# A change to a kernel

A Trainium2 kernel in Tile. Each change is traced through the code before it is run; then its result is given, and at the end why.

## The inputs

From the reference program:

~~~python
D_MODEL = 1024
BATCH = 1
SEQ = 256
DEPTH = 2
N_A_LAYERS = DEPTH // 2
N_B_LAYERS = DEPTH - N_A_LAYERS
MEM_TOKENS = 256
D_FF = 2816
HEAD_DIM = 64
MEM_HEADS = 4
MEM_WIDTH = MEM_HEADS * HEAD_DIM
MLSTM_HEADS = 4
MLSTM_HEAD_DIM = 192
MLSTM_WIDTH = MLSTM_HEADS * MLSTM_HEAD_DIM
MLSTM_CHUNK = 128
CONV_WIDTH = 4
DILATED_GROUPS = ((128, 1), (512, 4), (2048, 16))
HEADS_PER_GROUP = 4
N_DIL_HEADS = HEADS_PER_GROUP * len(DILATED_GROUPS)
DIL_WIDTH = N_DIL_HEADS * HEAD_DIM
A_IN_WIDTH = 4 * MLSTM_WIDTH + 2 * MLSTM_HEADS + MEM_WIDTH
B_IN_WIDTH = DIL_WIDTH + MEM_WIDTH
NUM_BUCKETS = 32
MAX_DISTANCE = 2048
RMS_EPS = 1e-6
NEG_INF = -1e30
ATTN_SCALE = HEAD_DIM ** -0.5
kernel_name = 'yoco_mlstm_dilated_macaron_hybrid'
_drawn_inputs = setup_inputs
def setup_inputs(seed: int = 0) -> dict:
    key = jax.random.key(seed)
    ks = iter(jax.random.split(key, 40))
    nrm = lambda shape, scale: jax.random.normal(next(ks), shape, jnp.float32) * scale
    gain = lambda shape: 1.0 + nrm(shape, 0.02)
    D, F = D_MODEL, D_FF
    return {
        'x': nrm((BATCH, SEQ, D), 1.0),
        'mem': nrm((BATCH, MEM_TOKENS, D), 1.0),
        'ffn1_norm': gain((DEPTH, D)),
        'ffn1_w_gate': nrm((DEPTH, D, F), D ** -0.5),
        'ffn1_w_up': nrm((DEPTH, D, F), D ** -0.5),
        'ffn1_w_down': nrm((DEPTH, F, D), F ** -0.5),
        'ffn2_norm': gain((DEPTH, D)),
        'ffn2_w_gate': nrm((DEPTH, D, F), D ** -0.5),
        'ffn2_w_up': nrm((DEPTH, D, F), D ** -0.5),
        'ffn2_w_down': nrm((DEPTH, F, D), F ** -0.5),
        'mix_norm': gain((DEPTH, D)),
        'mem_norm': gain((DEPTH, D)),
        'w_mem_kv': nrm((DEPTH, D, 2 * MEM_WIDTH), D ** -0.5),
        'mem_q_norm': gain((DEPTH, HEAD_DIM)),
        'mem_k_norm': gain((DEPTH, HEAD_DIM)),
        'a_w_in': nrm((N_A_LAYERS, D, A_IN_WIDTH), D ** -0.5),
        'a_conv': nrm((N_A_LAYERS, CONV_WIDTH, 2 * MLSTM_WIDTH), CONV_WIDTH ** -0.5),
        'a_gate_bias': jnp.concatenate([nrm((N_A_LAYERS, MLSTM_HEADS), 0.1),
                                        3.0 + nrm((N_A_LAYERS, MLSTM_HEADS), 0.5)], axis=-1),
        'a_h_norm': gain((N_A_LAYERS, MLSTM_HEADS, MLSTM_HEAD_DIM)),
        'a_w_out': nrm((N_A_LAYERS, MLSTM_WIDTH + MEM_WIDTH, D), (MLSTM_WIDTH + MEM_WIDTH) ** -0.5),
        'b_w_q': nrm((N_B_LAYERS, D, B_IN_WIDTH), D ** -0.5),
        'b_q_norm': gain((N_B_LAYERS, HEAD_DIM)),
        'b_w_out': nrm((N_B_LAYERS, DIL_WIDTH + MEM_WIDTH, D), (DIL_WIDTH + MEM_WIDTH) ** -0.5),
        'kv_norm': gain((D,)),
        'w_kv': nrm((D, 2 * DIL_WIDTH), D ** -0.5),
        'kv_k_norm': gain((HEAD_DIM,)),
        'rel_bias': nrm((NUM_BUCKETS, N_DIL_HEADS), 0.3),
    }
def setup_inputs(seed=0):
    import zlib
    import numpy as np
    out = dict(_drawn_inputs(seed))
    spreads = {}
    factors = {'ffn1_norm': 4.447,
     'ffn2_norm': 5.416,
     'mix_norm': 3.933,
     'mem_norm': 8.0,
     'mem_q_norm': 8.0,
     'mem_k_norm': 8.0,
     'a_h_norm': 6.461,
     'b_q_norm': 8.0,
     'kv_norm': 8.0,
     'kv_k_norm': 8.0,
     'rel_bias': 2.822}
    for name, (base, spread) in spreads.items():
        noise = np.random.default_rng([zlib.crc32(name.encode()), seed]).standard_normal(out[name].shape)
        drawn = base * np.exp(spread * noise) if base else spread * noise
        out[name] = __import__('jax').numpy.asarray(drawn.astype(out[name].dtype))
    for name, factor in factors.items():
        out[name] = (out[name] * factor).astype(out[name].dtype)
    return out
~~~

## The kernel

This version passes the check below. Parts that the changes do not touch are left out, as marked.

~~~python
from contextlib import ExitStack
import numpy as np
import concourse.bass as bass
import concourse.tile as tile
from concourse import mybir
F32 = mybir.dt.float32
F32R = mybir.dt.float32r
BF16 = mybir.dt.bfloat16
AF = mybir.ActivationFunctionType
ALU = mybir.AluOpType
AX = mybir.AxisListType
PSUM = bass.MemoryType.PSUM
DRAM = bass.MemoryType.DRAM
P = 128
D = 1024
NK = D // P
# ... lines 17 to 24 left out
RING = 8
RAW = 6
AHEAD = 3
SLACK = 0.8
# ... lines 29 to 34 stand in the diff
TAIL = 3
A_ORDER = (6, 7, 0, 1, 2, 3, 4, 5)
B_ORDER = (0, 2, 4, 6, 7, 1, 3, 5)
def _stream():
    units = []
    def proj(key, name, index, cols, each):
        k = 0
        while k < NK:
            n = min(each, NK - k)
            width = n * sum(b - a for _, a, b in cols)
            units.append((key + (k,), (name, index, cols, k, n), width))
# ... lines 46 to 51 left out
    def memory(layer):
        for m in range(2):
            units.append((("memT", layer, m), ("memT", None, None, m, 1), D))
        single(("mkv", layer), "w_mem_kv", layer, 0, 512, 2)
    def ffn(layer, which):
        g, u, d = (f"ffn{which}_w_{s}" for s in ("gate", "up", "down"))
        def gu(b):
            lo, hi = b * FB, (b + 1) * FB
            proj(("gu", layer, which, b), None, layer, ((g, lo, hi), (u, lo, hi)), 2)
        def dn(b):
            for c in range(2):
                rows = "turned" if turned(layer, which, b) else None
                units.append((("dn", layer, which, b, c), (d, layer, rows, 2 * b + c, 1), D))
        gu(0)
        for b in range(1, NB - 1):
            gu(b)
            if (layer, which, b) in MEMORY:
                memory(MEMORY[layer, which, b])
            if b > 1:
                dn(b - 2)
        gu(NB - 1)
        for b in range(NB - 3, NB):
            dn(b)
    ffn(0, 1)
    single(("a", "gq"), "a_gq", None, 0, 264, 3)
    for key, lo in (("q0", 0), ("k0", MW), ("v0", 2 * MW),
                    ("q1", 384), ("k1", MW + 384), ("v1", 2 * MW + 384),
# ... lines 79 to 81 left out
    ffn(0, 2)
    for b in range(3):
        single(("kv", b), "w_kv", None, b * 512, (b + 1) * 512, 2)
    ffn(1, 1)
# ... lines 86 to 90 left out
def _pack(units, w):
    parts = []
    for _, src, _ in units:
# ... lines 94 to 102 left out
        for cname, lo, hi in cols:
            a = w[cname][index] if index is not None else w[cname]
            pieces.append(a[k * P:(k + n) * P, lo:hi].reshape(n, P, hi - lo))
        parts.append(np.concatenate(pieces, axis=2).transpose(1, 0, 2).reshape(-1))
    return np.concatenate(parts)
def _bucket(dist):
    max_exact = 16
    d_f = np.maximum(dist, 1).astype(np.float32)
    large = max_exact + (np.log(d_f / np.float32(max_exact)) / np.float32(np.log(2048 / max_exact))
                         * np.float32(16)).astype(np.int32)
    large = np.minimum(large, 31)
    return np.where(dist < max_exact, dist, large)
def _consts():
# ... lines 116 to 124 stand in the diff
    mask = np.zeros((P, 384), np.float32)
# ... lines 126 to 132 stand in the diff
    a[-1] = [-step, n]
    return bass.AP(ap.tensor, ap.offset + (n - 1) * step, a)
class _Model:
    COST = {"scalar": (0.03, 0.9e-3), "vector": (0.07, 1.04e-3), "gpsimd": (0.24, 0.8e-3)}
# ... lines 137 to 146 left out
        self.banks = set()
        self.table = None
        self.latest = 0.0
        self.window, self.columns, self.fast = 0, 0.0, False
# ... lines 151 to 153 left out
        lo = ap.offset % a[0][0] if a[0][0] else ap.offset
        hi = lo + 1
# ... lines 156 to 161 left out
    def ready(self, ap, write=False, engine=None):
        name, lo, hi = self.span(ap)
# ... lines 164 to 167 left out
    def lag(self, before, engine, written=True):
# ... lines 169 to 172 left out
        name, lo, hi = self.span(ap)
# ... lines 174 to 178 left out
    def tile(self, key, bufs, t, bank=False):
        held = self.slots.setdefault(key, [])
        base = 0.0
        if len(held) >= bufs:
            old = held.pop(0)
            b, marks = self.marks.pop(old, (0.0, ()))
            base = max([b] + [m[2] + 0.2 for m in marks])
        held.append(t.tensor.name)
        if bank:
            self.banks.add(t.tensor.name)
        self.marks[t.tensor.name] = (base, [])
    def free(self, key, bufs):
        held = self.slots.get(key, [])
# ... lines 192 to 197 left out
        at = max([self.ready(a, False, "tensor") for a in ins] +
                 [self.ready(a, True, "tensor") for a in outs] + [self.clock["tensor"]])
# ... lines 200 to 205 left out
    def run(self, engine, cost, outs, ins, delay=0.0):
        at = max([self.ready(a, False, engine) for a in ins] +
                 [self.ready(a, True, engine) for a in outs] + [0.0])
# ... lines 209 to 219 left out
        self.model, self.name, self.engine = model, name, engine
# ... lines 221 to 255 left out
        self.model, self.pool, self.bufs, self.bank = model, pool, bufs, bank
    def tile(self, shape, dtype, tag=None, bufs=None, name=None):
        kw = {k: v for k, v in (("tag", tag), ("bufs", bufs)) if v is not None}
        t = self.pool.tile(shape, dtype, name=name, **kw)
        self.model.tile((id(self), tag or name), bufs or self.bufs, t[:], self.bank)
        return t
# ... lines 262 to 270 left out
class _Kernel:
    def __init__(self, tc, ctx, io, out, units):
        self.model = _Model()
        self.tc, self.nc, self.io, self.out = tc, _Engines(self.model, tc.nc), io, out
# ... lines 275 to 277 left out
        self.offset = []
        off = 0
        for _, src, width in units:
            self.offset.append(off)
            off += P * width
        self.tiles = {}
# ... lines 284 to 291 left out
        self.bank = 0
        self.holder = [None, None]
        def pool(name, bufs=1, **kw):
            return self.pool(ctx, name, bufs, **kw)
        self.const = pool("const")
        self.keep = pool("keep")
        self.rawp = pool("raw", RAW)
        self.ring = pool("ring", RING)
        self.work = pool("work", 2)
        self.small = pool("small", 8)
        self.mm = pool("mm", 2, space=PSUM)
        self.tp = pool("tp", 2, space=PSUM)
        self.acc = pool("acc", 4, space=PSUM)
        self.dram = pool("dram", space=DRAM)
        self.banks = {"tp": self.tp, "acc": self.acc}
        self.held = {"tp": 0, "acc": 0}
    def pool(self, ctx, name, bufs=1, **kw):
# ... lines 309 to 313 left out
    def spawn(self, steps):
        c = _Chain(steps, self.now)
        self.side.append(c)
        return c
# ... lines 318 to 347 left out
    def finish(self, *chains):
        for c in chains:
            while c is not None and not c.done:
                e = self.earliest() if not self.nested else c
                self.step(c if c.ready <= e.ready else e)
    def wait(self, *chains):
        for c in chains:
            while not c.done:
                self.model.latest = max(self.model.latest, c.ready + 0.01)
                yield
# ... lines 358 to 367 stand in the diff
            if t <= max(self.now, waited):
                break
            waited = t
            self.model.latest = max(self.model.latest, t)
# ... lines 372 to 379 stand in the diff
        raw = self.rawp.tile([P, 1024], F32, tag="raw", name=f"raw{i}")
        o = self.offset[i]
        src = self.io["wts"][o:o + P * width].rearrange("(p w) -> p w", p=P)
        for s in self.parts(i):
            self.nc.sync.dma_start(raw[:, s], src[:, s])
        self.raw[i] = raw
    def parts(self, i):
        n = self.units[i][2]
        return [slice(0, n // 2), slice(n // 2, n)] if i == 0 else [slice(0, n)]
    def emit_unit(self):
        i, self.next = self.next, self.next + 1
        key, _, width = self.units[i]
        hi = self.ring.tile([P, 1024], F32R, tag="hi", name=f"hi{i}")
        lo = self.ring.tile([P, 1024], F32R, tag="lo", name=f"lo{i}")
# ... lines 394 to 411 left out
        self.tiles[i] = (hi, lo, c)
# ... lines 413 to 426 left out
        at = max(model.ready(self.raw[i][:, :self.units[i][2]]),
                 model.free((id(self.ring), "hi"), RING), model.free((id(self.ring), "lo"), RING))
# ... lines 429 to 436 left out
        hi, lo, chain = self.tiles[i]
# ... lines 438 to 446 left out
    def matmul(self, out, lhsT, rhs, start, stop):
        self.pe.matmul(out, lhsT=lhsT, rhs=rhs, start=start, stop=stop)
        n = out.free_size()
        columns = n if lhsT.dtype == F32R else 4 * n
        self.model.product(columns, max(columns, 4 * lhsT.free_size()) if columns > n else n,
                           lhsT.partition_size(), [out], [lhsT, rhs])
    def transpose(self, out, in_, ident):
        self.pe.transpose(out, in_, ident)
        self.model.product(2 * P, 2 * P, P, [out], [in_])
# ... lines 456 to 465 left out
    def rpow(self, ss, n, scale):
# ... lines 467 to 469 left out
        nc.gpsimd.tensor_scalar(e[:, :n], ss, scale, EPS, ALU.mult, ALU.add)
        nc.gpsimd.tensor_tensor(r[:, :n], e[:, :n], self.mhalf[:, :n], ALU.pow)
        return r
    def rms(self, src, out, later=LATER):
        nc = self.nc
        yield from self.when(src)
        yield later
        ss = self.small.tile([P, 2], F32, tag="ss", name="ss")
        for h in range(2):
            junk = self.work.tile([P, 512], BF16, tag="junk", name="junk")
            nc.scalar.activation(junk, src[:, h * 512:(h + 1) * 512], AF.Square, scale=1.0 / 32.0,
                                 accum_out=ss[:, h:h + 1])
# ... lines 482 to 492 stand in the diff
            yield from self.split(hi[:, s, :], lo[:, s, :], ps[:, :len(chunks), :])
            self.leave("tp")
            return
        for j, c in enumerate(chunks):
            nc.scalar.activation(hi[:, c, :], ps[:, j, :], AF.Copy, scale=gain[:, c:c + 1])
            if j == 0:
                yield
        for j, c in enumerate(chunks):
# ... lines 501 to 512 stand in the diff
            yield from self.wait(self.normed[t][0])
# ... lines 514 to 524 stand in the diff
        return after
    def head_norm(self, src, n, out, rstd):
        nc = self.nc
        sq = self.work.tile([P, 512], F32, tag="sq", name="sq")
        nc.scalar.activation(sq[:, :n * 64], src, AF.Square, scale=rstd)
        nc.vector.tensor_scalar(out, src, rstd, None, ALU.mult)
        yield FREE
        ss = self.small.tile([P, 8], F32, tag="hss", name="hss")
        nc.vector.tensor_reduce(ss[:, :n], sq[:, :n * 64].rearrange("p (h e) -> p h e", e=64),
                                AX.X, ALU.add)
# ... lines 535 to 552 left out
            mt = self.work.tile([P, D], F32, tag="mem", name="mt")
# ... lines 554 to 579 left out
        self.bank = 1 - b
        ps = self.bank_of(b, str(key[0]))
# ... lines 582 to 585 left out
    def opening(self, ps, key):
        nc = self.nc
        self.xT = [self.xt_tiles(t) for t in range(2)]
        gain = self.gains[0]
# ... lines 590 to 630 left out
    def ffn(self, layer, which, after, memory=None):
        with ExitStack() as ctx:
            self.ffn_in(layer, which, after, memory, self.pool(ctx, f"ffn{layer}{which}"))
    def ffn_in(self, layer, which, after, memory, fp):
        nc = self.nc
        acc, chains, hT, blocks, made = [], {}, {}, {}, {}
        def activated(ps, t, out):
            yield from self.wait(self.stats[t])
            rstd = self.rstd[t]
            sil = self.work.tile([P, FB], F32, tag="ta", bufs=4, name="sil")
# ... lines 641 to 646 left out
                h = self.work.tile([P, FB], F32, tag="ta", bufs=4, name="h")
# ... lines 648 to 660 left out
                h = self.work.tile([P, FB], F32, tag="ta", bufs=4, name="h")
# ... lines 662 to 667 left out
        def placed(b, before):
            yield from self.wait(*before)
# ... lines 670 to 691 left out
        def dn(b, t):
            if len(acc) == t:
                self.freed_bank(*[made[t, i] for i in range(2)])
                acc.append([self.acc.tile([P, 512], F32, tag="acc", name=f"acc{t}{h}")
                            for h in range(2)])
            self.finish(chains.pop((b, t)))
            parts = hT.pop((b, t))
            last = b == NB - 1
            pairs = [(c, h) for h in range(2) for c in range(2)] if last else \
                    [(c, h) for c in range(2) for h in range(2)]
            for n, (c, h) in enumerate(pairs):
                wh, wl = self.get("dn", layer, which, b, c)
                self.until(max(self.model.ready(a) for a in (wl, parts[c][1])))
                f = slice(h * 512, (h + 1) * 512)
                self.mm3(acc[t][h], parts[c], (wh[:, f], wl[:, f]),
                         b == 0 and c == 0, last and c == 1)
                if last and n % 2:
                    nc.vector.scalar_tensor_tensor(self.x[t][:, f], acc[t][h], 0.5, self.x[t][:, f],
                                                   ALU.mult, ALU.add)
                    after(t, h)
                if h == 1:
                    self.release("dn", layer, which, b, c)
                self.tick()
        for b in range(NB - 1):
            if (layer, which, b) == (0, 1, 0):
                ps = [self.acc.tile([P, 512], F32, tag="acc", name="gups") for _ in range(2)]
                self.opening(ps, ("gu", 0, 1, 0))
                for t in range(2):
                    follow(0, t, self.spawn(hidden(0, t)(ps[t])))
                continue
            if (layer, which, b) == (0, 1, 1):
                ps = [self.acc.tile([P, 512], F32, tag="acc", name="gups") for _ in range(2)]
                self.both(ps, ("gu", 0, 1, 1))
                for t in range(2):
                    follow(1, t, self.spawn(hidden(1, t)(ps[t])))
            else:
                for t in range(2):
                    gu(b, t)
            if (layer, which, b) in MEMORY:
                memory()
            if 1 < b < NB - 1:
                for t in range(2):
                    dn(b - 2, t)
        gu(NB - 1, 0)
        dn(NB - 3, 0)
        gu(NB - 1, 1)
        dn(NB - 2, 0)
        dn(NB - 1, 0)
        for b in range(NB - 3, NB):
            dn(b, 1)
    def memory_kv(self, layer, pool):
# ... lines 743 to 745 left out
        mk = self.mk[layer]
        chains = []
        def keys(m):
            def steps(ps):
                kn = self.work.tile([P, 512], F32, tag="kn", name="kn")
                yield from self.wait(self.mem_stats[m])
# ... lines 752 to 761 left out
        ps, xT = [], []
        for k in range(0, NK, 2):
            for m in range(2):
# ... lines 765 to 771 left out
                for j in range(2):
                    s = slice(j * 512, (j + 1) * 512)
                    self.mm3(ps[m], (hi[:, k + j, :], lo[:, k + j, :]), (wh[:, s], wl[:, s]),
                             k + j == 0, k + j == NK - 1)
                self.release("mkv", layer, k)
                if k + 2 == NK:
                    self.release("memT", layer, m)
                    self.holder[m] = self.spawn(keys(m)(ps[m]))
                    chains.append(self.holder[m])
                self.tick()
        return kmT, vm, chains
    def memory_attn(self, qT, rq, mem, dst):
        nc = self.nc
        kmT, vm, chains = mem
        yield from self.wait(*chains)
# ... lines 787 to 798 stand in the diff
            yield
            both = self.work.tile([P, 2, 512], F32, tag="mem", name="mp")
            p = both[:, 0, :].rearrange("p (c m) -> p c m", c=2)
            pT = both[:, 1, :].rearrange("p (b t) -> p b t", b=4)
            den = self.small.tile([P, 2], F32, tag="den", name="den")
            for c in range(2):
                nc.scalar.activation(p[:, c, :], ps[:, c, :], AF.Exp, bias=nm[:, c:c + 1],
                                     scale=rq[:, j, c:c + 1], accum_out=den[:, c:c + 1])
            self.leave("acc")
# ... lines 808 to 814 stand in the diff
                    self.transpose(tp[:, 2 * c + m, :], p[:, c, m * P:(m + 1) * P], self.ident)
# ... lines 816 to 822 stand in the diff
            for m in range(2):
# ... lines 824 to 830 stand in the diff
    def out_part(self, key, t, acc, haT, order, chunks, after=None):
        nc = self.nc
        last = chunks[-1] == order[-1]
        pairs = [(c, h) for c in chunks for h in range(2)]
        if last:
            pairs = pairs[:-2 * TAIL] + [(c, h) for h in range(2) for c in chunks[-TAIL:]]
        for c, h in pairs:
            wh, wl = self.get(key, c)
            self.until(max(self.model.ready(a) for a in (wl, haT[c][1])))
            f = slice(h * 512, (h + 1) * 512)
            self.mm3(acc[h], haT[c], (wh[:, f], wl[:, f]),
# ... lines 842 to 850 left out
    def mixer_a(self, after):
        nc, io = self.nc, self.io
        with ExitStack() as ctx:
            mp = self.pool(ctx, "ma")
# ... lines 855 to 861 left out
            nc.sync.dma_start(hgain, bass.AP(hg.tensor, hg.offset, [[0, P], [1, MW]]))
            mq, mem = self.mq[0], self.mem
            vx = mp.tile([P, 2, 4, DK + 1], F32, name="vx")
            nc.gpsimd.memset(vx[:, :, :, DK:DK + 1], 1.0)
            qT = [mp.tile([P, 3, 256], F32, name=f"qT{i}") for i in range(2)]
            kT = [mp.tile([P, 3, 256], F32, name=f"kT{i}") for i in range(2)]
            qmT = [mp.tile([P, 2, P], F32, name=f"qmT{t}") for t in range(2)]
            rq = [mp.tile([P, 4], F32, name=f"rqa{t}") for t in range(2)]
            haM = [[mp.tile([P, 2, P], F32R, name=f"ham{t}{i}") for i in range(2)]
                   for t in range(2)]
            g = mp.tile([P, 2, 8], F32, name="g")
            ab = mp.tile([P, 2, 4], F32, name="ab")
# ... lines 874 to 879 stand in the diff
            def query(t):
                def steps(ps):
                    yield from self.wait(self.stats[t])
                    rstd = self.rstd[t]
                    nc.vector.scalar_tensor_tensor(g[:, t, :], ps[:, 256:264], rstd, gbias,
                                                   ALU.mult, ALU.add)
                    qn = self.work.tile([P, 512], F32, tag="kn", name="qn")
                    yield from self.query_rms(ps[:, :256], 4, qn[:, :256], rq[t], rstd)
                    yield
                    tp = yield from self.psum("tp", [P, 4, P], "tpq")
                    for c in range(2):
                        self.transpose(tp[:, c, :], qn[:, c * P:(c + 1) * P], self.ident)
# ... lines 892 to 895 left out
            def gates():
# ... lines 897 to 901 left out
                nc.scalar.activation(ab, ab, AF.Ln, bias=1.0)
                yield
                nc.vector.tensor_tensor(nlf, nlf, ab, ALU.add)
                yield
                pu = yield from self.psum("acc", [P, 512], "pu")
                self.matmul(pu[0:4, 0:P], nlf[:, 0, :], self.tri, True, False)
                self.matmul(pu[0:4, 0:P], g[:, 0, 0:4], self.ident, False, True)
                self.matmul(pu[0:4, P:2 * P], nlf[:, 0, :], self.ones, True, False)
                self.matmul(pu[0:4, P:2 * P], nlf[:, 1, :], self.tri, False, False)
                self.matmul(pu[0:4, P:2 * P], g[:, 1, 0:4], self.ident, False, True)
                nc.vector.tensor_copy(uT, pu[0:4, :256])
# ... lines 913 to 918 stand in the diff
                    for a, o in ((uT, 0), (ncg, 4)):
                        self.transpose(tpu[:, 8 * t + o:8 * t + o + 4], a[:, t * P:(t + 1) * P],
                                       self.ident[0:4, 0:4])
                nc.vector.tensor_copy(uc, tpu[:, :16].rearrange("p (t c) -> p t c", t=2))
                self.leave("tp")
                nc.vector.tensor_tensor(em, uc[:, :, 0:4], g[:, :, 0:4], ALU.subtract)
                nc.vector.tensor_tensor(em, em, uc[:, :, 4:8], ALU.add)
                yield
                nc.scalar.activation(em, em, AF.Exp)
            def conv(pre, base, dst):
                yield from self.when(*pre)
# ... lines 930 to 945 left out
            def qk(name, base, dst, between=lambda t: None):
                pre = []
                def copy(t):
                    def steps(ps):
                        pr = self.work.tile([P, 384], F32, tag="ta", bufs=4, name="pre")
                        nc.scalar.activation(pr, ps[:, :384], AF.Copy, scale=self.rstd[t])
                        pre.append(pr)
                        yield
                    return steps
# ... lines 955 to 958 left out
                return self.spawn(conv(pre, base, dst))
            def vproj(pair):
                def copy(t):
                    def steps(ps):
                        nc.scalar.activation(vx[:, t, 2 * pair:2 * pair + 2, 0:DK],
                                             ps[:, :384].rearrange("p (h e) -> p h e", h=2),
                                             AF.Copy, scale=self.rstd[t])
                        yield
                    return steps
                for t in range(2):
                    c = self.block(t, ("a", f"v{pair}"), 384, 2, copy(t))
# ... lines 970 to 984 stand in the diff
                    nc.gpsimd.affine_select(e[:, s], e[:, s], pattern=[[1, P]],
                                            compare_op=ALU.is_ge, fill=0.0, base=0,
                                            channel_multiplier=-1)
                yield
                yield from self.wait(*wait)
                yield from self.when(kT[pair], qT[pair], e)
                ps = yield from self.psum("acc", [P, 512], "sc")
                parts = ((0, slice(0, P)), (1, slice(0, 64))) if j == 0 else \
                        ((1, slice(64, P)), (2, slice(0, P)))
                for cols, s, t in ((slice(0, 256), slice(0, P), slice(0, 256)),
                                   (slice(256, 384), slice(P, 256), slice(P, 256))):
# ... lines 996 to 1009 left out
                den = self.small.tile([P, 2], F32, tag="dn", name="dn")
# ... lines 1011 to 1031 left out
            def heads(pair, wait):
                return [self.spawn(head(2 * pair + j, wait)) for j in range(2)]
            def oproj(pair, wait, ts):
                def gated(t):
                    def steps(ps):
                        sg = self.work.tile([P, 384], F32, tag="ta", bufs=4, name="sg")
                        nc.scalar.activation(sg, ps[:, :384], AF.Sigmoid, scale=self.rstd[t])
                        yield from self.wait(*wait)
# ... lines 1040 to 1044 left out
            def turned(t, parts):
                for chunks, waits in parts:
                    yield from self.wait(*waits)
# ... lines 1048 to 1051 left out
            def remember(t):
                yield from self.wait(*memory_chains[:t])
# ... lines 1054 to 1059 left out
            waits = [qk("q0", 0, qT[0], first_block), qk("k0", 6, kT[0])]
# ... lines 1061 to 1065 left out
            waits = [qk("q1", 3, qT[1]), qk("k1", 9, kT[1])]
# ... lines 1067 to 1072 left out
            for t in range(2):
                gated1 = oproj(1, chains1, [t])[0]
                tiles = self.xt_tiles(t)
# ... lines 1076 to 1080 left out
            acc = [[self.acc.tile([P, 512], F32, tag="acc", name=f"oacc{t}{h}") for h in range(2)]
# ... lines 1082 to 1085 left out
            for t in range(2):
                self.finish(rest[t])
                self.out_part("ao", t, acc[t], haT[t], A_ORDER, A_ORDER[5:], after)
    def shared_kv(self, again):
        nc, io = self.nc, self.io
        kp = self.shared
        self.kT = kp.tile([P, 6, 256], F32, name="kTs")
        self.v = kp.tile([P, 2, MW], F32, name="vs")
        self.bias = kp.tile([P, 12, 256], F32, name="bias")
        rel = kp.tile([32, 12], F32, name="rel")
        kg = self.kg
# ... lines 1097 to 1105 stand in the diff
            rr = self.work.tile([12, 384], F32, tag="ta", bufs=4, name="rr")
            nc.vector.tensor_tensor(rr, pb[0:12, :384], mask, ALU.add)
            self.leave("tp")
            diag = self.dram.tile([12, 384], F32, name="diag")
            nc.sync.dma_start(diag, rr)
            nc.sync.dma_start(self.bias,
                              bass.AP(diag.tensor, diag.offset, [[1, P], [384, 12], [1, 256]]))
        def taken(b, t):
            nk = (8, 4, 0)[b]
            def steps(ps):
                yield from self.wait(self.stats[t])
# ... lines 1117 to 1138 left out
    def mixer_b(self, after):
        nc, io = self.nc, self.io
        with ExitStack() as ctx:
            mp = self.pool(ctx, "mb")
            qg, mq = self.qg, self.mq[1]
            qT = [mp.tile([P, NK, P], F32, name=f"qTb{t}") for t in range(2)]
            rq = [mp.tile([P, 16], F32, name=f"rqb{t}") for t in range(2)]
            haT = [None, None]
            def query(b, t):
                def steps(ps):
                    qn = self.work.tile([P, 512], F32, tag="kn", name="qn")
                    yield from self.wait(self.stats[t])
                    rstd = self.rstd[t]
                    yield from self.query_rms(ps, 8, qn, rq[t][:, 8 * b:8 * b + 8], rstd)
                    yield
                    tp = yield from self.psum("tp", [P, 4, P], "tpq")
                    for c in range(4):
                        self.transpose(tp[:, c, :], qn[:, c * P:(c + 1) * P], self.ident)
                    if b == 0:
                        nc.scalar.activation(qT[t][:, 0:4, :], tp, AF.Copy, scale=qg)
                    else:
                        nc.scalar.activation(qT[t][:, 4:6, :], tp[:, 0:2, :], AF.Copy, scale=qg)
# ... lines 1161 to 1193 stand in the diff
                den = self.small.tile([P, 1], F32, tag="denb", name="denb")
                nc.scalar.activation(s, s, AF.Exp, bias=nm, accum_out=den)
# ... lines 1196 to 1202 stand in the diff
                    for q, (g, i) in enumerate(blocks[lo:lo + 3]):
                        self.transpose(tp[:, q, :], s[:, g, i * P:(i + 1) * P], self.ident)
                    yield
                    pt = self.work.tile([P, 3, P], F32, tag=("hh", "hl")[j % 2], bufs=5, name="pTb")
                    nc.scalar.copy(pt, tp[:, :3, :])
                    self.leave("tp")
                    pT += [pt[:, q, :] for q in range(3)]
            def values(t, p, lanes, pT, before):
                yield from self.wait(*lanes, *before)
                yield from self.when(pT[0][-1], pT[1][-1])
                ns = t + 1
                po = yield from self.psum("acc", [P, 4, P], "po")
                for g in range(3):
                    for i in range(ns):
                        for j in range(2):
                            h = 4 * g + 2 * p + j
                            self.matmul(po[j * 64:(j + 1) * 64, g, :],
                                        self.v[:, i, h * 64:(h + 1) * 64], pT[j][g * ns + i],
                                        i == 0, i == ns - 1)
                yield
                yield from self.split(*(a[:, p:p + 5:2, :] for a in haT[t]), po[:, :3, :])
                self.leave("acc")
            def remember(t, queries, before):
                yield from self.wait(*queries, *before)
                yield from self.memory_attn([qT[t][:, 6 + c, :] for c in range(2)],
                                            rq[t][:, 12:16], self.mem,
                                            lambda: [a[:, 6:8, :] for a in haT[t]])
            lanes, pairs, memory = [[], []], [[], []], [None, None]
            def attention(t):
# ... lines 1232 to 1243 stand in the diff
                chunks = [tuple(a[:, c, :] for a in haT[t]) for c in range(NK)]
                acc = [pool.tile([P, 512], F32, tag=tag, name=f"oacc{t}{h}") for h in range(2)]
                self.finish(pairs[t][0])
                self.out_part("bo", t, acc, chunks, B_ORDER, B_ORDER[:3])
                self.finish(memory[t])
                self.out_part("bo", t, acc, chunks, B_ORDER, B_ORDER[3:5])
                self.finish(pairs[t][1])
                self.out_part("bo", t, acc, chunks, B_ORDER, B_ORDER[5:], after)
# ... lines 1252 to 1254 left out
            out(0, self.mm, "mm")
            out(1, self.mm, "mm")
    def run(self, stop=None):
        nc, io = self.nc, self.io
# ... lines 1259 to 1265 stand in the diff
        nc.vector.memset(warm, 0.0)
        ps = self.tp.tile([P, 512], F32, tag="tp", name="warm")
        for _ in range(WARM):
            self.pe.matmul(ps, lhsT=warm[:, :P], rhs=warm, start=True, stop=True)
        g = self.const.tile([P, 78], F32, name="gains")
        self.gains = [g[:, i * NK:(i + 1) * NK] for i in range(9)]
        heads = [g[:, 72 + i:73 + i] for i in range(6)]
        self.mk, self.mq, self.kg, self.qg = heads[0:2], heads[2:4], heads[4], heads[5]
        self.xraw = [self.work.tile([P, 4, 2 * P], F32, tag="mem", name="xraw") for _ in range(2)]
        def load_xT(q):
            nc.sync.dma_start(self.xraw[q // 2][:, 2 * (q % 2):2 * (q % 2) + 2, :], io["xT"][q])
        def load_x(t):
            self.x.append(self.keep.tile([P, D], F32, name=f"x{t}"))
            nc.sync.dma_start(self.x[t], io["x"][0, t * P:(t + 1) * P, :])
            self.rstd[t] = self.keep.tile([P, 1], F32, tag=f"rstd{t}", bufs=2, name="rstd")
        nc.scalar.dma_start(g, io["gains"])
        table = self.const.tile([P, 1], F32, name="table")
# ... lines 1283 to 1286 left out
        self.load_unit()
        c = self.const.tile([P, 384], F32, name="consts")
        self.ident, self.tri, self.ones = (c[:, i * P:(i + 1) * P] for i in range(3))
        load_x(0)
# ... lines 1291 to 1298 stand in the diff
        then = self.then
        def memory(layer, pool):
            if layer == 0:
                self.memory_stats()
            self.mem = self.memory_kv(layer, pool)
        with ExitStack() as ctx:
            pool = self.pool(ctx, "memory")
            self.ffn(0, 1, store if stop == 1 else then(1), lambda: memory(0, pool))
            if stop == 1:
                return
            self.mixer_a(store if stop == 2 else then(2))
        if stop == 2:
# ... lines 1311 to 1317 stand in the diff
            self.ffn(1, 1, store if stop == 4 else then(5), lambda: memory(1, self.shared))
            if stop == 4:
                return
            self.mixer_b(store if stop == 5 else then(6))
        if stop == 5:
            return
        self.ffn(1, 2, store)
_PLAIN = ["x", "mem", "a_gate_bias", "a_h_norm", "rel_bias"]
def _arrays(inputs):
    w = {k: np.asarray(v) for k, v in inputs.items()}
# ... lines 1328 to 1345 left out
def _program(tc, units, io, out, stop=None):
# ... lines 1347 to 1349 left out
def kernel(**inputs):
# ... lines 1351 to 1354 left out
    io = {k: nc.dram_tensor(f"in_{k}", a.shape, mybir.dt.from_np(a.dtype), kind="ExternalInput").ap()
# ... lines 1356 to 1361 left out
~~~

## The check

Each version is built for the chip and then run in the instruction-level simulator with its race detector on. The run must end, and the outputs must be finite and agree with the reference within bounds. A version can fail by a data race, a semaphore race, a deadlock, NaN or inf, wrong values, a read of memory that it has not written, or a refusal by the build. The simulator fills memory that was never written with NaN and refuses most reads of bytes that still belong to an earlier tile. Tile gives a tile its slot at its first write; tiles of one tag take their slots in the order in which the code first writes them, while other ready work may be reordered; a deadlock over slots is found when the kernel is built. The race detector takes semaphore waits and drains, with what follows from them, as order. Queue order serves between TensorE's matmuls and transposes, except in the row-tile case below; on another engine it does not order a compute instruction's write after an earlier compute instruction's read, whatever the distance. It also counts as data races, when nothing orders them, two engines on one PSUM bank and 32-partition quadrant, reads included; two matmuls from different row tiles of one tiling mode into one bank and quadrant; and two Pool instructions in which different Q7 cores both read or both write the same 16 partitions, the cores being counted from each operand's start partition. A wait on an engine's compute instruction covers its earlier compute instructions. Most reads of SBUF or PSUM bytes last written under another tensor's name are refused, padding included.

## Change 1, to the kernel above

~~~diff
--- before.py
+++ after.py
@@ -29,6 +29,7 @@
 LATER = 1.5
 EARLY = 0.0
 WARM = 9
+PAUSE = 1.0
 def turned(layer, which, b):
     return b < NB - 1 and ((layer, which) != (0, 1) or b > 1)
 MEMORY = {(0, 1, 4): 0, (1, 1, 4): 1}
@@ -116,9 +117,6 @@
     ident = np.eye(P, dtype=np.float32)
     tri = np.triu(np.ones((P, P), np.float32))
     ones = np.ones((P, P), np.float32)
-    sel = np.zeros((P, 4, P), np.float32)
-    for h in range(4):
-        sel[h, h] = 1.0
     d = np.arange(384) - 127
     hot = np.zeros((P, 384), np.float32)
     hot[_bucket(np.maximum(d, 0)), np.arange(384)] = 1.0
@@ -126,7 +124,7 @@
     for h in range(12):
         window, dil = GROUPS[h // 4]
         mask[h] = np.where((d >= 0) & (d <= window) & (d % dil == 0), 0.0, NEG)
-    return np.concatenate([ident, tri, ones, sel.reshape(P, 512), hot, mask], axis=1)
+    return np.concatenate([ident, tri, ones, hot, mask], axis=1)
 def _rev(ap):
     a = [list(e) for e in ap.ap]
     step, n = a[-1]
@@ -358,10 +356,10 @@
     def when(self, *aps):
         self.model.latest = max([self.model.latest] + [self.model.ready(a) for a in aps])
         yield
-    def psum(self, pool, shape, name):
+    def psum(self, pool, shape, name, reserved=False):
         p, waited = self.banks[pool], 0.0
         while True:
-            if self.held[pool] >= p.bufs:
+            if self.held[pool] >= p.bufs and not reserved:
                 yield 0.05
                 continue
             t = self.model.free((id(p), pool), p.bufs) - EARLY
@@ -372,8 +370,17 @@
             yield
         self.held[pool] += 1
         return p.tile(shape, F32, tag=pool, name=name)
-    def leave(self, pool):
-        self.held[pool] -= 1
+    def psums(self, n, shape, name):
+        while self.held["acc"] + n > self.acc.bufs:
+            yield 0.05
+        self.held["acc"] += n
+        tiles = []
+        for _ in range(n):
+            tiles.append((yield from self.psum("acc", shape, name, True)))
+            self.held["acc"] -= 1
+        return tiles
+    def leave(self, pool, n=1):
+        self.held[pool] -= n
     def load_unit(self):
         i, self.loaded = self.loaded, self.loaded + 1
         width = self.units[i][2]
@@ -482,11 +489,14 @@
         yield
         nc.gpsimd.tensor_scalar(out, ss[:, 0:1], ss[:, 1:2], EPS, ALU.add, ALU.add)
         nc.gpsimd.tensor_tensor(out, out, self.mhalf[:, 0:1], ALU.pow)
-    def transposed(self, src, hi, lo, chunks, gain=None):
+    def transposed(self, src, hi, lo, chunks, gain=None, kept=None, old=False):
         nc = self.nc
-        ps = yield from self.psum("tp", [P, 4, P], "tps")
-        for j, c in enumerate(chunks):
-            self.transpose(ps[:, j, :], src[:, c * P:(c + 1) * P], self.ident)
+        if old:
+            ps = kept[:, chunks[0]:chunks[-1] + 1, :]
+        else:
+            ps = yield from self.psum("tp", [P, 4, P], "tps")
+            for j, c in enumerate(chunks):
+                self.transpose(ps[:, j, :], src[:, c * P:(c + 1) * P], self.ident)
         yield
         if gain is None:
             s = slice(chunks[0], chunks[-1] + 1)
@@ -501,12 +511,15 @@
             g = gain[:, c:c + 1]
             nc.vector.scalar_tensor_tensor(lo[:, c, :], ps[:, j, :], g, hi[:, c, :].bitcast(F32),
                                            ALU.mult, ALU.subtract)
-        self.leave("tp")
+        if kept is not None and not old:
+            nc.scalar.copy(kept[:, chunks[0]:chunks[-1] + 1, :], ps)
+        if not old:
+            self.leave("tp")
     def xt_tiles(self, t):
         hi = self.keep.tile([P, NK, P], F32R, tag=f"xh{t}", name=f"xh{t}")
         lo = self.keep.tile([P, NK, P], F32R, tag=f"xl{t}", name=f"xl{t}")
         return hi, lo
-    def norm(self, t, h, gain, later):
+    def norm(self, t, h, gain, later, keep, old):
         if h == 0:
             self.xT[t] = self.xt_tiles(t)
         else:
@@ -514,11 +527,14 @@
         yield from self.when(self.x[t][:, h * 512:(h + 1) * 512])
         if later:
             yield later
-        yield from self.transposed(self.x[t], *self.xT[t], [4 * h + j for j in range(4)], gain)
-    def then(self, gain, old=False, later=0.0):
+        if keep and h == 0:
+            self.kept[t] = self.work.tile([P, NK, P], F32, tag="mem", name="xr")
+        yield from self.transposed(self.x[t], *self.xT[t], [4 * h + j for j in range(4)], gain,
+                                   self.kept[t] if keep or old else None, old)
+    def then(self, gain, old=False, keep=False, later=0.0):
         def after(t, h):
             self.normed[t] = self.normed[t][:1] if h else []
-            self.normed[t].append(self.spawn(self.norm(t, h, self.gains[gain], t * later)))
+            self.normed[t].append(self.spawn(self.norm(t, h, self.gains[gain], t * later, keep, old)))
             if h and not old:
                 self.rstd[t] = self.keep.tile([P, 1], F32, tag=f"rstd{t}", bufs=2, name="rstd")
                 self.stats[t] = self.spawn(self.rms(self.x[t], self.rstd[t], LATER + later))
@@ -787,12 +803,13 @@
         yield from self.when(kmT, vm, *qT)
         rq = rq.rearrange("p (c j) -> p j c", j=2)
         turned = []
-        for j in range(2):
-            r = slice(j * 64, (j + 1) * 64)
-            ps = yield from self.psum("acc", [P, 2, 256], "ms")
-            for c in range(2):
+        scores = yield from self.psums(2, [P, 2, 256], "ms")
+        for c in range(2):
+            for j, ps in enumerate(scores):
+                r = slice(j * 64, (j + 1) * 64)
                 self.matmul(ps[:, c, :], qT[c][r, :], kmT[r, c, :], True, True)
-            yield
+        yield
+        for j, ps in enumerate(scores):
             nm = self.small.tile([P, 2], F32, tag="nm", name="nm")
             nc.vector.tensor_reduce(nm, ps, AX.X, ALU.max, negate=True)
             nc.vector.tensor_tensor(nm, nm, rq[:, j, :], ALU.mult)
@@ -808,7 +825,9 @@
             yield
             nc.vector.reciprocal(den, den)
             nc.vector.tensor_tensor(p, p, den.unsqueeze(2).to_broadcast([P, 2, 256]), ALU.mult)
-            yield
+            yield PAUSE
+            turned.append((p, pT))
+        for p, pT in turned:
             tp = yield from self.psum("tp", [P, 4, P], "tpp")
             for c in range(2):
                 for m in range(2):
@@ -816,7 +835,6 @@
             yield
             nc.scalar.copy(pT, tp)
             self.leave("tp")
-            turned.append(pT)
             yield
         po = yield from self.psum("acc", [P, 4, P], "po")
         for c in range(2):
@@ -824,7 +842,7 @@
                 for j in range(2):
                     h = 2 * c + j
                     self.matmul(po[j * 64:(j + 1) * 64, c, :], vm[:, m, h * 64:(h + 1) * 64],
-                                turned[j][:, 2 * c + m, :], m == 0, m == 1)
+                                turned[j][1][:, 2 * c + m, :], m == 0, m == 1)
         yield
         yield from self.split(*dst(), po[:, :2, :])
         self.leave("acc")
@@ -874,6 +892,7 @@
             nlf = mp.tile([P, 2, 4], F32, name="nlf")
             uT = mp.tile([4, 256], F32, name="uT")
             ncg = mp.tile([4, 256], F32, name="ncg")
+            ncb = mp.tile([P, 4, 256], F32, name="ncb")
             uc = mp.tile([P, 2, 8], F32, name="uc")
             em = mp.tile([P, 2, 4], F32, name="em")
             ha = [mp.tile([P, MW], F32, name=f"ha{t}") for t in range(2)]
@@ -913,6 +932,9 @@
                 self.leave("acc")
                 nc.vector.tensor_tensor_scan(ncg, uT, uT, 0.0, ALU.max, ALU.max)
                 nc.vector.tensor_scalar(ncg, ncg, -1.0, None, ALU.mult)
+                spread = self.dram.tile([4, 256], F32, name="spread")
+                nc.sync.dma_start(spread, ncg)
+                nc.sync.dma_start(ncb, bass.AP(spread.tensor, spread.offset, [[0, P], [256, 4], [1, 256]]))
                 yield
                 tpu = yield from self.psum("tp", [P, 512], "tpu")
                 for t in range(2):
@@ -970,15 +992,12 @@
                 self.finish(c)
             def head(h, wait):
                 pair, j = divmod(h, 2)
-                yield from self.when(uc, ncg)
-                pe = yield from self.psum("acc", [P, 512], "pe")
-                self.matmul(pe[:, :256], self.sel[0:4, h * P:(h + 1) * P], ncg, True, True)
+                yield from self.when(uc, ncb)
                 e = self.work.tile([P, 384], F32, tag="hh", bufs=5, name="e")
-                nc.vector.tensor_scalar(e[:, 0:256], pe[:, 0:256], uc[:, 0, h:h + 1], 0.0,
+                nc.vector.tensor_scalar(e[:, 0:256], ncb[:, h, :], uc[:, 0, h:h + 1], 0.0,
                                         ALU.add, ALU.min)
-                nc.vector.tensor_scalar(e[:, 256:384], pe[:, P:256], uc[:, 1, h:h + 1], 0.0,
+                nc.vector.tensor_scalar(e[:, 256:384], ncb[:, h, P:256], uc[:, 1, h:h + 1], 0.0,
                                         ALU.add, ALU.min)
-                self.leave("acc")
                 yield
                 nc.scalar.activation(e, e, AF.Exp)
                 for s in (slice(0, P), slice(256, 384)):
@@ -1097,9 +1116,9 @@
         def biases():
             nc.sync.dma_start(rel, io["rel_bias"])
             hot = self.work.tile([32, 384], F32, tag="ta", bufs=4, name="hot")
-            nc.sync.dma_start(hot, io["consts"][0:32, 896:1280])
+            nc.sync.dma_start(hot, io["consts"][0:32, 384:768])
             mask = self.work.tile([12, 384], F32, tag="ta", bufs=4, name="mask")
-            nc.sync.dma_start(mask, io["consts"][0:12, 1280:1664])
+            nc.sync.dma_start(mask, io["consts"][0:12, 768:1152])
             yield 8.0
             pb = yield from self.psum("tp", [P, 512], "pb")
             self.matmul(pb[0:12, :384], rel, hot, True, True)
@@ -1161,33 +1180,42 @@
                         nc.scalar.activation(qT[t][:, 6:8, :], tp[:, 2:4, :], AF.Copy, scale=mq)
                     self.leave("tp")
                 return steps
-            def attend(t, j, queries, before, pT):
+            def score(t, p, queries, before, out):
                 yield from self.wait(*queries, *before)
                 yield from self.when(qT[t], rq[t])
+                n = (t + 1) * P
+                lanes = range(2 * p, 2 * p + 2)
+                if t == 0:
+                    banks = yield from self.psums(2, [P, 4, P], "pa")
+                    ps = [[bank[:, g, :] for g in range(3)] for bank in banks]
+                    tiles = [self.work.tile([P, 3, P], F32, tag="ta", bufs=4, name="s")
+                             for _ in lanes]
+                else:
+                    banks = yield from self.psums(3, [P, 2, 256], "pa")
+                    other = yield from self.psum("tp", [P, 2, 256], "pb")
+                    ps = [[banks[0][:, 0, :], banks[0][:, 1, :], banks[2][:, 0, :]],
+                          [banks[1][:, 0, :], banks[1][:, 1, :], other[:, 0, :]]]
+                    tiles = [mp.tile([P, 3, 256], F32, tag="s", bufs=2, name="s") for _ in lanes]
+                for g in range(3):
+                    for i, j in enumerate(lanes):
+                        h = 4 * g + j
+                        r = slice((h % 2) * 64, (h % 2) * 64 + 64)
+                        self.matmul(ps[i][g], qT[t][r, h // 2, :], self.kT[r, h // 2, :n], True, True)
+                yield
+                for i, j in enumerate(lanes):
+                    for g in range(3):
+                        h = 4 * g + j
+                        nc.vector.scalar_tensor_tensor(tiles[i][:, g, :], ps[i][g],
+                                                       rq[t][:, h:h + 1], _rev(self.bias[:, h, :n]),
+                                                       ALU.mult, ALU.add)
+                self.leave("acc", len(banks))
+                if t:
+                    self.leave("tp")
+                out.extend(tiles)
+            def attend(t, j, scored, tiles, pT):
+                yield from self.wait(scored)
                 ns = t + 1
-                n = ns * P
-                if t == 0:
-                    s = self.work.tile([P, 3, P], F32, tag="ta", bufs=4, name="s")
-                    pa = yield from self.psum("acc", [P, 4, P], "pa")
-                    ps = [pa[:, g, :] for g in range(3)]
-                else:
-                    s = mp.tile([P, 3, 256], F32, tag="s", bufs=2, name="s")
-                    pa = yield from self.psum("acc", [P, 2, 256], "pa")
-                    pb = yield from self.psum("acc", [P, 2, 256], "pb")
-                    ps = [pa[:, 0, :], pa[:, 1, :], pb[:, 0, :]]
-                for g in range(3):
-                    h = 4 * g + j
-                    r = slice((h % 2) * 64, (h % 2) * 64 + 64)
-                    self.matmul(ps[g], qT[t][r, h // 2, :], self.kT[r, h // 2, :n], True, True)
-                yield
-                for g in range(3):
-                    h = 4 * g + j
-                    nc.vector.scalar_tensor_tensor(s[:, g, :], ps[g], rq[t][:, h:h + 1],
-                                                   _rev(self.bias[:, h, :n]),
-                                                   ALU.mult, ALU.add)
-                self.leave("acc")
-                if t:
-                    self.leave("acc")
+                s = tiles[j % 2]
                 nm = self.small.tile([P, 1], F32, tag="nmb", name="nmb")
                 nc.vector.tensor_reduce(nm, s, AX.XY, ALU.max, negate=True)
                 yield
@@ -1196,7 +1224,7 @@
                 yield
                 nc.vector.reciprocal(den, den)
                 nc.vector.tensor_scalar(s, s, den, None, ALU.mult)
-                yield
+                yield PAUSE
                 blocks = [(g, i) for g in range(3) for i in range(ns)]
                 for lo in range(0, len(blocks), 3):
                     tp = yield from self.psum("tp", [P, 4, P], "tpp")
@@ -1232,12 +1260,12 @@
                 queries = [self.block(t, ("bq", b), 512, 2, query(b, t)) for b in range(2)]
                 haT[t] = self.xt_tiles(t)
                 for p in range(2):
-                    pT = [[], []]
+                    pT, tiles = [[], []], []
+                    before = lanes[0][2 * p:2 * p + 2] + pairs[0][p:p + 1] if t else []
+                    before += lanes[t][:2] if t and p else []
+                    scored = self.spawn(score(t, p, queries, before, tiles))
                     for j in range(2):
-                        before = [lanes[t - 1][2 * p + j]] if t else []
-                        before += lanes[t][j:j + 1] if t and p else []
-                        before += pairs[0][p:p + 1] if t else []
-                        lanes[t].append(self.spawn(attend(t, 2 * p + j, queries, before, pT[j])))
+                        lanes[t].append(self.spawn(attend(t, 2 * p + j, scored, tiles, pT[j])))
                     pairs[t].append(self.spawn(values(t, p, lanes[t][2 * p:], pT, [])))
                 memory[t] = self.spawn(remember(t, queries, memory[:t]))
             def out(t, pool, tag):
@@ -1259,7 +1287,7 @@
         self.x, self.xT = [], [None, None]
         self.rstd, self.stats, self.normed = [None, None], [None, None], [[], []]
         self.mem_rstd = [self.keep.tile([P, 1], F32, name=f"memr{m}") for m in range(2)]
-        self.mem_stats = [None, None]
+        self.mem_stats, self.kept = [None, None], [None, None]
         self.mhalf = self.const.tile([P, 16], F32, name="mhalf")
         nc.gpsimd.memset(self.mhalf, -0.5)
         warm = self.const.tile([P, 512], BF16, name="warm")
@@ -1291,8 +1319,6 @@
         self.load_unit()
         load_x(1)
         nc.sync.dma_start(c, io["consts"][:, 0:3 * P])
-        self.sel = self.const.tile([4, 512], F32, name="sel")
-        nc.sync.dma_start(self.sel, io["consts"][0:4, 384:896])
         def store(t, h):
             f = slice(h * 512, (h + 1) * 512)
             nc.sync.dma_start(self.out[0, t * P:(t + 1) * P, f], self.x[t][:, f])
@@ -1311,7 +1337,7 @@
             return
         with ExitStack() as ctx:
             self.shared = self.pool(ctx, "shared")
-            self.ffn(0, 2, store if stop == 3 else then(3))
+            self.ffn(0, 2, store if stop == 3 else then(3, keep=True))
             if stop == 3:
                 return
             self.shared_kv(then(4, True))
~~~

### Trace

1. The diff, hunk by hunk.
- `PAUSE`: a model delay.
- `_consts`: `sel` dropped; `hot` and `mask` move 512 columns left.
- `psum(reserved)`, `psums(n)`, `leave(pool, n)`: trace-time counters `held["acc"]`, `held["tp"]`.
- `transposed`, `norm`, `then`: new tile `xr`, tag "mem" of `work`, [P, 8, 128] fp32, filled from "tp", reread when `old`.
- `memory_attn`: both score banks taken together; transposes moved behind both softmaxes.
- `mixer_a`: `ncb` [P, 4, 256] and DRAM `spread` replace the `pe` matmul.
- `biases`: slices 384:768 and 768:1152.
- `mixer_b`: `attend` split into `score` and `attend`; 2 "acc" banks at t=0, 3 "acc" plus 1 "tp" at t=1; new `before` lists.
- `run`: `self.kept`, `sel` load removed, `then(3, keep=True)`.

2. Constants. The new layout is ident 0:128, tri 128:256, ones 256:384, hot 384:768, mask 768:1152. The loads read `[0:32, 384:768]` and `[0:12, 768:1152]`, 384 columns each, matching the tiles. The one printed reader of `self.sel` goes with the `pe` matmul.

3. Counter arithmetic. `psums(2)` from held 0: `+= n` gives 2; `psum` adds 1 (3), `-= 1` (2); again 3, then 2. It ends at n. `memory_attn` calls `self.leave("acc")` once per j, twice for the two score banks. `score` leaves `len(banks)`, plus "tp" when t is 1. In `transposed`, "tp" is taken and left only when `old` is false, given a gain. Counts balance.

4. Can `held` lock up at trace time? `score` at t=1 holds 3 "acc" while it asks for "tp". The printed takers of "tp" (`tpq`, `tpp`, `tps`, `pb` in `biases`) call `leave("tp")` without asking for "acc" in between. `memory_attn` has left both banks before `tpp`. No hold-and-wait cycle forms. Neither `out` call draws on "acc": both pass `self.mm`.

5. Slot order on "acc" (4 slots). `psums` yields between allocations, and the matmuls come later, so another chain may take a tile in between. At t=1 three are reserved, so `self.held[pool] >= p.bufs` admits one other. A slot is given at first write, and any tile from `psum` written while four are held is one of those four. Every earlier tile has had its readers written before its `leave`. In `score` the six `scalar_tensor_tensor` lines precede `self.leave("acc", len(banks))`; in `memory_attn` the two `Exp` precede it. At most four such tiles are unread at any write of one of them; the tiles made directly with `self.acc.tile` are not counted in `held`.

6. Row tiles in `score`. h = 4g + j, so r follows j % 2: lane i=0 uses rows 0:64, lane i=1 rows 64:128. The Trainium skill, PSUM — Partial Sum Buffer, states that different row tiles may not write one bank at the same time. At t=0 lane 0 writes `banks[0]`, lane 1 `banks[1]`. At t=1 lane 0 writes `banks[0]` (g=0,1) and `banks[2]` (g=2); lane 1 writes `banks[1]` and `other`. For p=1, g=2: h=10 goes to `banks[2]`, h=11 to `other`. Each bank sees one row tile. Shapes: n=256, output [128, 256] fp32, 1 KiB, two to a bank; every matmul has start and stop true, so nothing accumulates. `memory_attn` likewise gives `scores[j]` rows j*64 only.

7. Tag "mem", 2 slots, new tenant `xr`. Size 8 × 128 × 4 = 4096 bytes, equal to `mt` and `mp`. `if keep and h == 0` makes one tile per t: both slots are taken at the end of `ffn(0, 2)`. They are last read under `then(4, True)`, which `shared_kv` receives as `again`. Does another "mem" tile get written in between? `mt` belongs to `memory_stats`, called only `if layer == 0`. `mp` next appears in `mixer_b`, after `ffn(1, 1)`, whose matmuls need the gain-4 `xT`, hence all `kept` reads. The earlier `mp` tiles of `mixer_a` are finished before its output projection.

8. Who writes `kept` before it is read? `nc.scalar.copy(kept[:, chunks[0]:chunks[-1] + 1, :], ps)` covers 0:4 at h=0 and 4:8 at h=1; h=1 first waits on `self.normed[t][0]`, so `self.kept[t]` exists. The `old` h=0 chain opens `self.xt_tiles(t)`, single-slot tags `xh{t}`, `xl{t}`, so it has to follow the kv matmuls that read both halves of the gain-3 tiles; those are written by the same chains that copy. One gap: the h=1 copy comes after the `if j == 0: yield`, but in the same step as the `lo` writes, which the matmuls need. The call of `again` is in left-out lines. Value: `x[t]` has no printed write between gain 3 and gain 4, so the copy equals a fresh transpose.

9. The added copy and its neighbours. ScalarE reads `ps` for `hi`, VectorE reads it for `lo`, then ScalarE reads the same "tp" bank again. Reads by two engines on one bank count as a race. Tile serialises same-bank pairs of two engines inside one PSUM tensor, and all three groups name the one tile `tps`, so the copy waits on the last `lo` instruction. With `old`, the `scalar_tensor_tensor` has two SBUF inputs, `kept` and `hi`, both from partition 0, and `g` also from partition 0: same quadrant, legal.

10. `memory_attn`, two `mp` tiles live. j=0 takes slot 0 at its `Exp`, j=1 slot 1; both live until `po`. The earlier form also kept both `pT` until `po`, so the peak is still 2. A second caller would need a third slot; `remember` waits on `memory_chains[:t]` in `mixer_a` and on `memory[:t]` in `mixer_b`. `turned[j][1][:, 2 * c + m, :]` is the `pT` block filled by `nc.scalar.copy(pT, tp)`.

11. `ncb`. `spread` is [4, 256]; the read pattern `[[0, P], [256, 4], [1, 256]]` reaches element 3 × 256 + 255 = 1023, the last one, under `spread.tensor`, so Tile sees write then read on the same tile. The zero step is on the source; the Trainium skill, DMA: Bandwidth & Descriptors, allows a repeating source. `ncb[p, h, :]` = `ncg[h, :]`, what `sel` produced. Emission order: `when` alone does not wait for a chain, but `uc` is written later in `gates` than `ncb`, and `head` read `uc` already; any order that serves `uc` serves `ncb`. The removed block held the `pe` matmul with its "acc" take and leave.

12. Space. Pool "ma" grows 4096 bytes per partition; "const" loses `sel`, 2048 bytes. Net 2048; the total cannot be formed from the printed lines.

13. Score tiles in SBUF. At t=1, tag "s" has 2 slots; `score(1, 1)` has `before += lanes[t][:2]`, so both p=0 lanes have written their transposes first. At t=0, p=0 and p=1 make four "ta" tiles on 4 slots, as many as the four old lanes did. Tag "hh"/"hl", 5 slots: t=1 waits on `pairs[0][p]` through `scored`. `tiles[j % 2]` is filled by `out.extend(tiles)` before `scored` is done. `before` is a fresh list, so `+=` leaves `lanes` intact.

14. Weighing. No printed line yields a fault. The riskiest new accesses are the interleaved row-tile matmuls, closed by the `ps = [[banks[0]...], [banks[1]..., other[:, 0, :]]]` split, and the `kept` reread, closed by the copy in `transposed`. Remaining doubt lies in SBUF space and in slot order after the schedule shifts. The forecast is a pass.

Verdict before the run: it passes the check (chance of passing: 72 in 100).

### Result

The version passed the check. It also gave the right result on a Trainium2 chip.

## Why change 1 passed

A near version failed with a data race:

~~~text
PsumBankConflict: PSUM bank conflict (core 0): PE WRITE(pa_7064) and the earlier PE WRITE(pa_7064) both use PSUM bank 6, partitions 0-31, and nothing orders them: the earlier instruction is PE instruction #3548 and engine PE is only synchronized with PE instructions through #3536. PSUM collision: two Tensor Engine matmuls from different row tiles (stationary operands at SBUF partitions 0 and 64, tiling mode 64x128) write the same PSUM bank quadrant (partitions 0-127 and 0-127) without ordering. The PE array runs different row tiles of one tiling mode concurrently; on trn2 this is NRT error 1004 (PSUM_COLLISION) at 4 or more fp32 columns per matmul and silently wrong sums at 1-2 columns.
[cut]
~~~

From that version to this one (the hunks that bear on the fault; 8 others are left out):

~~~diff
--- before.py
+++ after.py
@@ -1178,15 +1187,13 @@
                 lanes = range(2 * p, 2 * p + 2)
                 if t == 0:
-                    banks = []
-                    for _ in lanes:
-                        banks.append((yield from self.psum("acc", [P, 4, P], "pa")))
+                    banks = yield from self.psums(2, [P, 4, P], "pa")
                     ps = [[bank[:, g, :] for g in range(3)] for bank in banks]
                     tiles = [self.work.tile([P, 3, P], F32, tag="ta", bufs=4, name="s")
                              for _ in lanes]
                 else:
-                    banks = []
-                    for _ in range(3):
-                        banks.append((yield from self.psum("acc", [P, 2, 256], "pa")))
-                    ps = [[banks[j][:, 0, :], banks[j][:, 1, :], banks[2][:, j, :]] for j in range(2)]
+                    banks = yield from self.psums(3, [P, 2, 256], "pa")
+                    other = yield from self.psum("tp", [P, 2, 256], "pb")
+                    ps = [[banks[0][:, 0, :], banks[0][:, 1, :], banks[2][:, 0, :]],
+                          [banks[1][:, 0, :], banks[1][:, 1, :], other[:, 0, :]]]
                     tiles = [mp.tile([P, 3, 256], F32, tag="s", bufs=2, name="s") for _ in lanes]
                 for g in range(3):
@@ -1202,6 +1209,7 @@
                                                        rq[t][:, h:h + 1], _rev(self.bias[:, h, :n]),
                                                        ALU.mult, ALU.add)
-                for _ in banks:
-                    self.leave("acc")
+                self.leave("acc", len(banks))
+                if t:
+                    self.leave("tp")
                 out.extend(tiles)
             def attend(t, j, scored, tiles, pT):
~~~

The exposed place is the matmul loop of the new `score`: `for g in range(3): for i, j in enumerate(lanes)` alternates stationary operands at partitions 0:64 and 64:128, which are two row tiles. The rule comes from the Trainium skill, PSUM — Partial Sum Buffer: different row tiles may not write one bank and quadrant at the same time, and software has to order them. The message states the same rule.

The near version had `banks[2][:, j, :]` for both lanes, so at g=2 two consecutive matmuls (h=8 and 9, or 10 and 11) wrote the two 1 KiB halves of one bank on partitions 0-127. The message names one tile, `pa_7064`, for both writes, with stationary operands at partitions 0 and 64. Among the printed "pa" tiles only `banks[2]` at t=1 is shared by both lanes. Disjoint columns do not help, and queue order does not serve across row tiles.

This version sends lane 1's third block to `other[:, 0, :]`, a separate tile from `self.psum("tp", [P, 2, 256], "pb")`, released by `if t: self.leave("tp")`. Each of the four banks receives one row tile. In the starting kernel `attend` took its own `pa` and `pb` per j, so r was constant within a bank.

The trace in hindsight. The forecast was right. Step 6 decided it: it applied the row-tile rule and followed h=10 to `banks[2]` and h=11 to `other`, the split that the near version lacked. No step's conclusion is shown false, but the list in step 4 is incomplete: `tpu` in `gates` is also a printed taker of "tp", and it too leaves without asking for "acc".

Some steps rested on left-out lines: step 8 on the call of `again`, step 10 on how `memory_chains` is filled, step 11 on the spawn order of `gates` and `head`, step 7 on where the earlier `mp` tiles end. Step 12 could not form the space total. The result settles both doubts of step 14: the build found room for `ncb` and no cycle over slots.

To carry over. When a change interleaves matmuls of one tiling mode whose stationary operands start at partitions 0 and 64, list the PSUM tile of every output and check that no bank and quadrant receives both row tiles without a wait or an explicit drain; different columns of one bank are not a separation.
